# A change to a kernel

A Trainium2 kernel in Tile. Each change is traced through the code before it is run; then its result is given, and at the end why.

## The inputs

From the reference program:

~~~python
D_MODEL = 1024
BATCH = 1
SEQ = 512
DEPTH = 1
PLE_DIM = 256
MLA_HEADS = 8
QK_NOPE_DIM = 64
QK_ROPE_DIM = 32
V_HEAD_DIM = 64
Q_LORA_RANK = 384
KV_LORA_RANK = 256
ROPE_THETA = 10000.0
Q_BLOCK = 128
CONV_CHANNELS = 512
CONV_WIDTH = 31
MLA_WIDTH = MLA_HEADS * V_HEAD_DIM
D_MIX = MLA_WIDTH + CONV_CHANNELS
IN_PROJ_DIM = Q_LORA_RANK + KV_LORA_RANK + QK_ROPE_DIM + 2 * CONV_CHANNELS
D_FF = 2816
FFN_CONV_WIDTH = 3
NORM_EPS = 1e-6
DEPTH_2 = 2
N_A_LAYERS = DEPTH_2 // 2
N_B_LAYERS = DEPTH_2 - N_A_LAYERS
N_HEADS = 16
HEAD_DIM = 64
N_KV_GROUPS = 4
HEADS_PER_GROUP = N_HEADS // N_KV_GROUPS
D_FF_2 = 4 * D_MODEL
CONV_WIDTH_2 = 3
CMP_BLOCK = 32
CMP_STRIDE = 16
SEL_BLOCK = 64
SEL_TOP_N = 16
WINDOW = 512
PHI_HIDDEN = 256
N_BUCKETS = 32
MAX_DISTANCE = 128
EPS = 1e-6
NEG_INF = -1e30
FORCED_SCORE = 1e9
_drawn_inputs = setup_inputs
def setup_inputs(seed=0):
    out = dict(first_inputs(seed))
    for name, value in second_inputs(seed + 1).items():
        if name != "x":
            out[name + "_2"] = value
    return out
def setup_inputs(seed=0):
    import zlib
    import numpy as np
    out = dict(_drawn_inputs(seed))
    spreads = {}
    factors = {'g_q_a': 4.992,
     'g_kv_a': 3.269,
     'conv_b': 8.456,
     'conv_ln_b': 18.153,
     'ffn_dw_b': 8.0,
     'g_ple': 2.901,
     'kv_norm_2': 4.213,
     'cmp_pe_k_2': 8.0,
     'cmp_pe_v_2': 4.277,
     'conv_ln_g': 2.925}
    for name, (base, spread) in spreads.items():
        noise = np.random.default_rng([zlib.crc32(name.encode()), seed]).standard_normal(out[name].shape)
        drawn = base * np.exp(spread * noise) if base else spread * noise
        out[name] = __import__('jax').numpy.asarray(drawn.astype(out[name].dtype))
    for name, factor in factors.items():
        out[name] = (out[name] * factor).astype(out[name].dtype)
    return out
~~~

## The kernel

This version passes the check below. Parts that the changes do not touch are left out, as marked.

~~~python
import math
import numpy as np
import concourse.bass as bass
from concourse import mybir
FT = mybir.dt.float32
FR = mybir.dt.float32r
I32 = mybir.dt.int32
OP = mybir.AluOpType
AF = mybir.ActivationFunctionType
PSUM = bass.MemoryType.PSUM
T = 512
D = 1024
KT = D // 128
MH = 8
NH = 16
DFF1 = 2816
FT1 = DFF1 // 128
DFF2 = 4096
EPS = 1e-6
BIG = 1.0e30
CW = 31
ALL = slice(0, T)
HALVES = (slice(0, T // 2), slice(T // 2, T))
CHUNKS = ((0, 3), (3, 5), (5, 7), (7, 8))
_NEXT = [[("q", 0), ("q", 1)], [("k",)], [("v",)], []]
def _with_out(c):
    return [*_NEXT[:2], _NEXT[2] + [("p", c, 0, 4)], _NEXT[3] + [("p", c, 4, 8)]]
TASKS = [*_NEXT, *_with_out(0), *_with_out(1), [], [], [("p", 2, 0, 2)], [("p", 2, 2, 8)]]
PLACE = (2, 0, 0, 0) * 3 + (0, 0, 0, 0)
SPREAD = (0, 0, 8, 16, 24, 30, 30, 30, 30)
_COLS = [("g_mix_pre", 8), ("g_q_a", 3), ("g_kv_a", 2), ("conv_w", 4 * CW), ("conv_b", 4),
# ... lines 32 to 41 left out
NCOL = _n
def _vec(v):
    return np.asarray(v).reshape(-1, 128).T
def _units(w):
    w = np.asarray(w)
    k, m = w.shape
    return np.ascontiguousarray(
        w.reshape(k // 128, 128, m // 128, 128).transpose(2, 1, 0, 3).reshape(m // 128, 128, k))
def _unit(w):
    w = np.asarray(w)
    k, m = w.shape
    return np.ascontiguousarray(w.reshape(k // 128, 128, m).transpose(1, 0, 2).reshape(128, -1))
def _blocks(w):
    w = np.asarray(w)
    m = w.shape[1]
    a = w.reshape(4, 2, 128, m // 256, 2, 128).transpose(3, 4, 1, 2, 0, 5).reshape(m // 256, 2, 2, 128, 512)
    b = [a[:, i, j] for i, j in ((0, 0), (0, 1), (1, 1), (0, 0), (1, 0), (1, 0), (1, 1))]
    return np.ascontiguousarray(np.concatenate(b, 2))
def _buckets():
    dist = np.arange(T, dtype=np.int32)
    logd = np.log(np.maximum(dist, 1).astype(np.float32) / np.float32(16))
    large = 16 + (logd / np.float32(math.log(128 / 16)) * np.float32(16)).astype(np.int32)
    return np.where(dist < 16, dist, np.minimum(large, 31))
def _rope_consts():
    inv = np.float32(10000.0) ** (-np.arange(0, 32, 2, dtype=np.float32) / np.float32(32))
    r = np.zeros((128, 3), np.float32)
    for d in range(32):
        r[d] = (inv[d % 16], math.pi / 2, 1.0)
        r[32 + d] = (inv[d % 16], 0.0, -1.0 if d < 16 else 1.0)
    return r
def _pack(I):
    f = np.float32
    A = {}
# ... lines 75 to 78 left out
    rep = np.zeros((64, 128), f)
# ... lines 80 to 177 left out
def _body(tc, A, out):
    nc = tc.nc
    V, S, P, G = nc.vector, nc.scalar, nc.tensor, nc.gpsimd
    gp = tc.alloc_tile_pool(name="gp", bufs=1, reuse_waits="tile")
    wp = tc.alloc_tile_pool(name="wp", bufs=2, reuse_waits="tile")
    sp = tc.alloc_tile_pool(name="sp", bufs=2, reuse_waits="tile")
# ... lines 184 to 186 left out
    def psum_phase(name, **n):
        if ps[0] is not None:
            ps[0].release()
        ps[0] = tc.alloc_tile_pool(name=name, bufs=1, space=PSUM, reuse_waits="tile") if n else None
        banks.clear()
        banks.update(n)
    def pool(name, bufs=1, right=False):
        return tc.alloc_tile_pool(name=name, bufs=bufs, reuse_waits="tile",
                                  side="right" if right else "left")
    def temp_phase(name, right=True, at=None, **n):
        tp[:] = [at or pool(name, right=right), n]
    def scratch(tag):
        return tp[0].tile([128, T], FT, name=tag, bufs=tp[1][tag])
    def bank(tag):
        return ps[0].tile([128, T], FT, name=tag, bufs=banks[tag])
    x = [gp.tile([128, T], FT, name=f"x{k}") for k in range(KT)]
    cols = gp.tile([128, NCOL], FT, name="cols")
    nc.sync.dma_start(cols[:, :8], A["cols"][:, :8])
    nc.sync.dma_start(x[0], A["x"][0])
    ones = gp.tile([128, 1], FT, name="ones")
    V.memset(ones, 1.0)
    mhalf = gp.tile([128, 4], FT, name="mhalf")
    V.memset(mhalf, -0.5)
    warm = gp.tile([128, 4], FT, name="warm")
    S.activation(warm, mhalf, AF.Square)
    def col(name, i):
        c = _COL0[name] + i
        return cols[:, c:c + 1]
    def unit(src, gain=None, eng=V, pl=None, size=1024, bufs=(2, 2), dst=None, chunks=1):
        n = src.shape[-1]
        pl = pl or wp
        raw = pl.tile([128, size], FT, name="raw", bufs=bufs[0])[:, :n]
        for i in range(chunks):
            a = slice(i * n // chunks, (i + 1) * n // chunks)
            nc.sync.dma_start(raw[:, a], src[:, a])
        if gain is not None:
            r3 = raw.rearrange("p (k c) -> p k c", k=KT)
            c0 = _COL0[gain]
            G.tensor_tensor(r3, r3, cols[:, c0:c0 + KT, None].to_broadcast([128, KT, n // KT]), op=OP.mult)
        hi, lo = dst or (pl.tile([128, size], FR, name=w, bufs=bufs[1])[:, :n] for w in ("whi", "wlo"))
        for i in range(chunks):
            a = slice(i * n // chunks, (i + 1) * n // chunks)
            S.copy(hi[:, a], raw[:, a])
            eng.tensor_tensor(lo[:, a], raw[:, a], hi[:, a], op=OP.subtract)
        return hi, lo
    def split(src, h, l, scale=None, eng=None):
        if scale is None:
            S.copy(h, src)
            (eng or V).tensor_tensor(l, src, h, op=OP.subtract)
        else:
            S.activation(h, src, AF.Copy, scale=scale)
            V.scalar_tensor_tensor(l, src, scale, h, op0=OP.mult, op1=OP.subtract)
        return h, l
    def split_in(pl, tag, src, scale=None, bufs=None, eng=None):
        h = pl.tile([128, T], FR, name=tag + "h", bufs=bufs)
        l = pl.tile([128, T], FR, name=tag + "l", bufs=bufs)
        return split(src, h, l, scale, eng)
    def mm(acc, u, acts, m=128, c0=0, cols_=128, first=True, last=True, ts=None):
        hi, lo = u
        n = len(acts)
        if ts is not None:
            acc, acts = acc[:, ts], [(h[:, ts], l[:, ts]) for h, l in acts]
        for k, (h, l) in enumerate(acts):
            s = slice(k * cols_ + c0, k * cols_ + c0 + m)
            P.matmul(acc, hi[:, s], h, start=first and k == 0, stop=False)
            P.matmul(acc, hi[:, s], l, start=False, stop=False)
            P.matmul(acc, lo[:, s], h, start=False, stop=last and k == n - 1)
    def gemms(us, acts):
        accs = [bank("mm") for _ in us]
        return accs, [lambda a=a, u=u, ts=ts: mm(a, u, acts, ts=ts) for ts in HALVES for a, u in zip(accs, us)]
    def gemm(src, acts, u=None, tag="mm"):
        acc = bank(tag)
        mm(acc, u or unit(src), acts)
        return acc
    B11, B12, B21, B22, T1, T3, T2, T4 = range(8)
    def pair_sums(k, gain, pl, tpl):
        b, s = [pl.tile([128, 1024], FT, name=f"y{p}").rearrange("p (a t) -> p a t", a=4) for p in "hl"]
        for i in range(2):
            S.activation(b[:, 2 * i:2 * i + 2], x[k + i].rearrange("p (a t) -> p a t", a=2), AF.Copy,
                         scale=col(gain, k + i))
        V.tensor_tensor(s[:, 0], b[:, B11], b[:, B12], op=OP.subtract)
        V.tensor_tensor(s[:, 1], b[:, B22], b[:, B12], op=OP.subtract)
        V.scalar_tensor_tensor(s[:, 2], s[:, 0], -1.0, b[:, B22], op0=OP.mult, op1=OP.subtract)
        V.scalar_tensor_tensor(s[:, 3], s[:, 2], -1.0, b[:, B21], op0=OP.mult, op1=OP.subtract)
        return split(s, *(tpl.tile([128, 4, T // 2], FR, name=f"xt{k}{p}") for p in "hl"))
    def slots(tiles, sums):
        return [[p[:, ts] for p in t] for t in tiles for ts in HALVES] + [[p[:, i] for p in sums] for i in range(4)]
    def pair_units(src, pl):
        a, s = [wp.tile([128, 1024], FT, name="raw", bufs=2) for _ in range(2)]
        z = pl.tile([128, 512], FT, name="zraw")
        nc.sync.dma_start(s, src[:, 1024:2048])
        nc.gpsimd.dma_start(s, src[:, 2048:3072], accum_op=OP.add)
        nc.sync.dma_start(a, src[:, :1024])
        nc.sync.dma_start(z, src[:, 3072:])
        ua, us = [split(r, *(wp.tile([128, 1024], FR, name=w, bufs=2) for w in ("whi", "wlo"))) for r in (a, s)]
        uz = split(z, *(pl.tile([128, 512], FR, name=f"z{p}") for p in "hl"))
        uy = [pl.tile([128, 1024], FR, name=f"y{p}") for p in "hl"]
        a = a[:, 512:]
        V.tensor_tensor(z, s[:, 512:], z, op=OP.add)
        split(z, *(p[:, :512] for p in uy))
        V.tensor_tensor(a, z, a, op=OP.add)
        split(a, *(p[:, 512:] for p in uy))
        return ua, us, uy, uz
    def fast_pair(us, xps, pl, fill):
        ua, us_, uy, uz = us
        H = T // 2
        y1 = bank("y1")[:, :H]
        y4 = bank("mm")[:, :H]
        y2 = bank("mm")[:, :H]
        def prod(acc, u, c0, slot, first):
            hi, lo = u
            for j, xp in enumerate(xps):
                h, l = xp[slot]
                s = slice(c0 + 128 * j, c0 + 128 * j + 128)
                P.matmul(acc, hi[:, s], h, start=first and j == 0, stop=False, skip_group_check=True)
                P.matmul(acc, hi[:, s], l, start=False, stop=False, skip_group_check=True)
                P.matmul(acc, lo[:, s], h, start=False, stop=j == 3, skip_group_check=True)
        def copy(acc):
            t = pl.tile([128, H], FT, name="yc", bufs=4)
            S.copy(t, acc)
            return t
        prod(y1, ua, 0, B11, True)
        p1 = copy(y1)
        prod(y4, us_, 0, T1, True)
        p5 = copy(y4)
        prod(y2, ua, 512, B21, True)
        t1 = tmp()
        V.tensor_tensor(t1[:, :H], y2, p1, op=OP.add)
        prod(y1, uy, 0, T2, False)
        u2 = copy(y1)
        prod(y4, uy, 512, B22, False)
        V.tensor_tensor(t1[:, H:], y4, u2, op=OP.add)
        yield t1
        fill()
        prod(y1, us_, 512, T3, False)
        t2 = tmp()
        V.tensor_tensor(t2[:, H:], y1, p5, op=OP.add)
        fill()
        prod(y1, uz, 0, T4, False)
        S.copy(t2[:, :H], y1)
        yield t2
        fill()
        fill()
    class SumSq:
        def __init__(self, n, fast=False, whole=False):
            self.n, self.k, self.sum, self.last, self.fast = n, [0, 0], None, [None, None], fast
            self.whole = whole
        def add(self, src, ts=ALL):
            hs = [i for i in range(2) if ts in (ALL, HALVES[i])]
            k = self.k[hs[0]]
            if k == 0:
                self.sum = self.sum or scratch("ssq")
                S.activation(self.sum[:, ts], src[:, ts], AF.Square)
            else:
                s = scratch("sq")
                S.activation(s[:, ts], src[:, ts], AF.Square)
                if k < self.n - 1 or self.whole:
                    a = self.sum[:, ts]
                    (V if k >= self.n - 2 or self.fast else G).tensor_tensor(a, a, s[:, ts], op=OP.add)
                else:
                    for i in hs:
                        self.last[i] = s
            for i in hs:
                self.k[i] += 1
        def rstd(self, scale=None, ts=ALL):
            p = bank("t")
            b0, n = ts.start // 128, (ts.stop - ts.start) // 128
            for i in range(n):
                b = b0 + i
                tiles = [self.sum] if self.whole else [self.sum, self.last[b // 2]]
                for j, a in enumerate(tiles):
                    P.matmul(p[:, i:i + 1], a[:, b * 128:(b + 1) * 128], ones, start=j == 0, stop=a is tiles[-1])
            mv = sp.tile([128, 4], FT, name="mv")[:, :n]
            if scale is None:
                V.tensor_scalar(mv, p[:, :n], 1.0 / (128 * self.n), EPS, op0=OP.mult, op1=OP.add)
            else:
                scale = scale[:, b0:b0 + n]
                V.scalar_tensor_tensor(mv, p[:, :n], 1.0 / (128 * self.n), scale, op0=OP.mult, op1=OP.mult)
                V.tensor_tensor(mv, mv, scale, op=OP.mult)
                V.tensor_scalar(mv, mv, EPS, None, op0=OP.add)
            y = sp.tile([128, 4], FT, name="y")[:, :n]
            G.tensor_tensor(y, mv, mhalf[:, :n], op=OP.pow)
            a = sp.tile([128, 4], FT, name="a")[:, :n]
            V.tensor_tensor(a, mv, y, op=OP.mult)
            V.tensor_tensor(a, a, y, op=OP.mult)
            V.tensor_scalar(a, a, -0.5, 1.5, op0=OP.mult, op1=OP.add)
            r = sp.tile([128, 4], FT, name="r", bufs=4)[:, :n]
            V.tensor_tensor(r, y, a, op=OP.mult)
            if scale is not None:
                V.tensor_tensor(r, r, scale, op=OP.mult)
            return r
    def rows(c, p=None, ts=ALL):
        p = p or bank("t")
        for i in range((ts.stop - ts.start) // 128):
            a = ts.start + i * 128
            P.transpose(p[:, a:a + 128], c[:, i:i + 1].to_broadcast([128, 128]), ident)
        return p
    def row_tile(c, square=False):
        r = sp.tile([128, T], FT, name="R", bufs=2)
        S.activation(r, rows(c), AF.Square if square else AF.Copy)
        return r
    def rms(tiles, square=False):
        s = SumSq(len(tiles), whole=True)
        for t in tiles:
            s.add(t)
        c = s.rstd()
        return c, row_tile(c, square)
    def tmp():
        return scratch("tmp")
    def softmax(pl, passes, tab, gate, bufs):
        nm = pl.tile([128, 4], FT, name="nm", bufs=bufs)
        rs = pl.tile([128, 4], FT, name="rs", bufs=bufs)
        c = pl.tile([128, 4], FT, name="cf", bufs=bufs)
        w = [None] * 4
        pw = pl.tile([128, 1280], FT, name="pw", bufs=bufs)
# ... lines 402 to 423 left out
    def weigh(pl, w, vst, o, first, last):
        segs = ((0,), (1,), (2, 3)) if first else ((2, 3), (1,), (0,))
        for js in segs:
# ... lines 427 to 434 left out
            h = pl.tile([128, T], FR, name="pth", bufs=3)
            l = pl.tile([128, T], FR, name="ptl", bufs=3)
# ... lines 437 to 442 left out
    def fold(pl, o, dst, par, ts=ALL, copy=S.copy):
        t = pl.tile([128, T], FT, name="fold", bufs=1)
        a, b = (slice(0, 64), slice(64, 128)) if par == 0 else (slice(64, 128), slice(0, 64))
        copy(t[a, ts], o[b, ts])
        V.tensor_tensor(dst[a, ts], o[a, ts], t[a, ts], op=OP.add)
    def post_norm(src, F, gain, xg, scale=None, ts=ALL):
        for k in range(KT):
            t = tmp()[:, ts]
            V.scalar_tensor_tensor(t, src[k][:, ts], col(gain, k), F[:, ts], op0=OP.mult, op1=OP.mult)
            xk = x[k][:, ts]
            (V if k < 4 else G).tensor_tensor(xk, xk, t, op=OP.add)
            split(xk, xg[k][0][:, ts], xg[k][1][:, ts], scale and col(scale, k))
    def parts(pl, n, bufs=None):
        return [[pl.tile([128, T], FR, name=(f"xg{p}" if bufs else f"xg{k}{p}"), bufs=bufs) for p in "hl"]
                for k in range(n)]
    psum_phase("ps0", mm=6, t=2)
    mx = pool("mx")
    qa = [[mx.tile([128, T], FR, name=f"qa{c}{p}") for p in "hl"] for c in range(3)]
    kva = [[mx.tile([128, T], FR, name=f"kva{c}{p}") for p in "hl"] for c in range(2)]
    temp_phase("tp1", right=False, tmp=3, ssq=2, sq=3)
    cp = [mx.tile([128, CW - 1 + T], FT, name=f"cp{c}") for c in range(4)]
    rope = [mx.tile([128, T], FT, name=f"rope{par}") for par in range(2)]
    G.memset(rope[0][:64], 1.0)
    G.memset(rope[1][64:], 1.0)
    for c in range(4):
        G.memset(cp[c][:, :CW - 1], 0.0)
    xgp = pool("xg1", right=True)
    first = [unit(A["w_in"][0], chunks=2)]
    xg = []
    s1 = SumSq(KT, fast=True)
    for k in range(KT):
        if k > 0:
# ... lines 475 to 477 left out
        if k == 2:
            first.append(unit(A["w_in"][1]))
        h, l = (xgp.tile([128, T], FR, name=f"xg{k}{p}") for p in "hl")
        begin = S.activation(h, x[k], AF.Copy, scale=col("g_mix_pre", k))
        V.scalar_tensor_tensor(l, x[k], col("g_mix_pre", k), h, op0=OP.mult, op1=OP.subtract)
        xg.append((h, l))
    with tc.issue_after(begin.ins):
        for k in range(KT):
            s1.add(x[k])
    ident = gp.tile([128, 128], FT, name="ident")
    nc.sync.dma_start(ident, A["ident"])
    r1 = s1.rstd()
    R1 = row_tile(r1)
    mask = gp.tile([128, T], FT, name="mask")
    nc.sync.dma_start(mask, A["mask"])
    conv_y = [None] * 4
    def conv_taps(c, ks=range(CW - 1)):
        with tc.high_priority(offset=-5000):
            for k in ks:
                w = col("conv_w", c * CW + k)
                if c % 2 == 0:
                    t = mx.tile([128, T], FT, name="tap", bufs=2)
                    S.activation(t, cp[c][:, k:k + T], AF.Copy, scale=w)
                    G.tensor_tensor(conv_y[c], conv_y[c], t, op=OP.add)
                else:
                    V.scalar_tensor_tensor(conv_y[c], cp[c][:, k:k + T], w, conv_y[c], op0=OP.mult, op1=OP.add)
    def conv_in(c):
        pg = gemm(A["w_in"][2 * c], xg, first.pop(0) if first else None)
        pa = gemm(A["w_in"][2 * c + 1], xg, first.pop(0) if first else None)
        gt = tmp()
        V.tensor_tensor(gt, pg, R1, op=OP.mult)
        S.activation(gt, gt, AF.Sigmoid)
        V.tensor_tensor(gt, gt, R1, op=OP.mult)
        V.tensor_tensor(cp[c][:, CW - 1:], pa, gt, op=OP.mult)
        conv_y[c] = mx.tile([128, T], FT, name=f"cy{c}")
        S.activation(conv_y[c], cp[c][:, CW - 1:], AF.Identity, bias=col("conv_b", c),
                     scale=col("conv_w", c * CW + CW - 1))
# ... lines 515 to 518 left out
    posi = xgp.tile([64, T], I32, name="posi")
    nc.sync.dma_start(posi, bass.AP(tensor=A["pos"].tensor, offset=A["pos"].offset, ap=[[0, 64], [1, T]]))
    posf = xgp.tile([64, T], FT, name="posf")
    V.tensor_copy(posf, posi)
    rep = gp.tile([64, 128], FT, name="rep")
    nc.sync.dma_start(rep, A["rep"])
    MAGIC = 12582912.0
    C1 = 6.28125
# ... lines 527 to 529 left out
    n = xgp.tile([64, T], FT, name="rn")
# ... lines 531 to 537 left out
    V.tensor_scalar(tb, tb, ph, None, op0=OP.add)
    V.tensor_scalar(tb, tb, 3.1415925, -3.1415925, op0=OP.min, op1=OP.max)
    S.activation(tb, tb, AF.Sin)
    V.tensor_scalar(tb, tb, sg, None, op0=OP.mult)
    S.copy(rope[0][64:], tb)
    sk = SumSq(2)
    for c in range(2):
        acc = gemm(A["w_in"][8 + c], xg)
        sk.add(acc)
        split(acc, *kva[c], col("g_kv_a", c))
    ukr = unit(A["w_kr"])
    acc = bank("mm")
    mm(acc[:64], ukr, xg, m=64, cols_=64)
    kt_ = xgp.tile([64, T], FT, name="kr")
    V.tensor_tensor(kt_, acc[:64], rope[1][:64], op=OP.mult)
    V.tensor_tensor(kt_, kt_, R1[:64], op=OP.mult)
    prep = bank("mm")
    P.matmul(prep, rep, kt_, start=True, stop=True)
    krr = split_in(mx, "krr", prep)
    sq_ = SumSq(3)
    for c in range(3):
        acc = gemm(A["w_in"][10 + c], xg)
        sq_.add(acc)
        split(acc, *qa[c], col("g_q_a", c))
    ck = sk.rstd(r1)
    Fk = row_tile(ck)
    cq = sq_.rstd(r1)
    Fq = row_tile(cq)
    for par in range(2):
        V.scalar_tensor_tensor(rope[par], rope[par], -rope_sc, Fq, op0=OP.mult, op1=OP.mult)
# ... lines 568 to 570 left out
    psum_phase("ps1", mm=3, s=2, t=2, o=1)
    at = pool("at1", right=True)
    ukb = unit(A["w_kb"], dst=[at.tile([128, 1024], FR, name=f"ukb{p}") for p in "hl"])
    uvb = unit(A["w_vb"])
    vt = at.tile([128, 4, MH // 2, 192], FT, name="vt")
    G.memset(vt[:, :, :, 64:128], 0.0)
    for i in range(4):
        acc = bank("mm")
# ... lines 579 to 587 left out
    def weigh1(w, vst, o, par):
        for js in ((0,), (1,), (2, 3)):
# ... lines 590 to 592 left out
            for j in js:
                seg.append((j, n))
                for i in range(j, 4):
                    P.transpose(t[:, n:n + 128], w[i][:, 128 * j:128 * j + 128], ident)
                    n += 128
            p = at.tile([128, T], FT, name="pt", bufs=3)
            S.copy(p[:, :n], t[:, :n])
            for j, a in seg:
                P.matmul(o[:, 128 * j:], vst(j), p[:, a:a + 128 * (4 - j)], start=par == 0 and j == 0,
                         stop=par == 1 and j == 3)
    cs = []
    def conv_norm(part):
        if part == 0:
# ... lines 606 to 610 left out
            for i in range(4):
                P.matmul(p[:, i:i + 1], s12[:, i * 128:(i + 1) * 128], ones, start=True, stop=True)
            mu = sp.tile([128, 4], FT, name="mu")
            V.tensor_scalar(mu, p[:, :4], 1.0 / 512, None, op0=OP.mult)
            MU = tmp()
# ... lines 616 to 619 left out
        else:
            RL = tmp()
            S.copy(RL, rows(ss.rstd()))
            for c in range(4):
                V.tensor_tensor(conv_y[c], conv_y[c], RL, op=OP.mult)
                S.activation(conv_y[c], conv_y[c], AF.Silu, scale=col("conv_ln_g", c), bias=col("conv_ln_b", c))
                h = mx.tile([128, T], FR, name=f"cs{c}")
                l = mx.tile([128, CW - 1 + T], FR, name=f"cp{c}")
                cs.append(split(conv_y[c], h, l[:, :T]))
    ss = SumSq(4, whole=True)
    o1 = []
    accs = {}
    def start_out(m):
        with tc.high_priority(offset=-300):
            accs[m] = bank("mm")
            mm(accs[m], unit(A["w_o"][m][:, :384]), o1[:3], last=False)
    for hp in range(MH // 2):
        acc = bank("mm")
        mm(acc, ukb, kva, c0=128 * hp, cols_=512)
        ka = {}
        kf = at.tile([128, T], FT, name="kf", bufs=1)
        V.tensor_tensor(kf, acc, Fk, op=OP.mult)
        for par in range(2):
            a = slice(0, 64) if par == 0 else slice(64, 128)
            b = slice(64, 128) if par == 0 else slice(0, 64)
            kh = at.tile([128, T], FR, name="kh", bufs=4)
            kl = at.tile([128, T], FR, name="kl", bufs=4)
            split(kf[a], kh[a], kl[a], eng=G if hp else V)
            nc.sync.dma_start(kh[b].bitcast(FT), krr[0][b].bitcast(FT))
            nc.sync.dma_start(kl[b].bitcast(FT), krr[1][b].bitcast(FT))
            ka[par] = (kh, kl)
        o = bank("o")
        for par in range(2):
# ... lines 653 to 658 left out
            qf = at.tile([128, T], FT, name="qf", bufs=1)
            begin = V.tensor_tensor(qf, acc, tq[par], op=OP.mult)
            qh = at.tile([128, T], FR, name="qh", bufs=2)
            ql = at.tile([128, T], FR, name="ql", bufs=2)
# ... lines 663 to 676 left out
        accs[m] = bank("s")
# ... lines 678 to 680 left out
    e = [ep.tile([128, T], FT, name=f"e{k}") for k in range(KT)]
# ... lines 682 to 684 left out
    mix = [cv.tile([128, T], FT, name=f"mix{m}") for m in range(KT)]
    sm = SumSq(8)
    def mixed(m, acc, ts=ALL):
        S.copy(mix[m][:, ts], acc[:, ts])
        sm.add(mix[m], ts)
# ... lines 690 to 692 left out
    def halves_of(u):
        return [[w[:, 512 * i:512 * i + 512] for w in u] for i in range(2)]
# ... lines 695 to 698 left out
        accs[m] = bank(tag)
    F = []
    for ts, ms in zip(HALVES, ((4, 5, 6, 7), (6, 7, 4, 5))):
# ... lines 702 to 709 left out
    for k in range(2):
        t = cv.tile([128, T], FT, name="pin", bufs=2)
# ... lines 712 to 714 left out
    def embed(ms, pl):
        for m in ms:
            u = [pl.tile([128, 256], FR, name=f"up{p}", bufs=2) for p in "hl"]
            S.copy(e[m], gemm(None, pt, unit(A["w_ple_proj"][m], dst=u)))
    u0 = [unit(A[w][0]) for w in ("w_gate", "w_up")]
# ... lines 720 to 724 left out
    xg = parts(xgp, KT, 9)
# ... lines 726 to 728 left out
    u1 = [unit(A[w][1], dst=[up.tile([128, 1024], FR, name=f"{w}{p}") for p in "hl"], eng=G)
          for w in ("w_gate", "w_up")]
    acc0, steps = gemms(u0 + u1[:1], xg)
    F = rows(r, None, HALVES[1])
# ... lines 733 to 736 left out
    ahead = [acc0[:2], acc0[2:]]
# ... lines 738 to 740 left out
    dn = [ff.tile([128, T], FT, name=f"dn{k}") for k in range(KT)]
    def gate_up(f):
        return [gemm(A[w][f], xg) for w in ("w_gate", "w_up")]
    r2, R2 = rms(x)
    sd = SumSq(8)
    for ch in range(3):
        hid = []
        for f in range(8 * ch, min(8 * ch + 8, FT1)):
            pg, pu = ahead.pop(0) if f < 2 else gate_up(f)
            gpad = ff.tile([128, 2 + T], FT, name="gpad", bufs=2)
# ... lines 751 to 758 left out
            V.tensor_tensor(y, pu, y, op=OP.mult)
            hid.append(split_in(ff, "hid", y, bufs=10))
        for m in range(KT if ch < 2 else 3):
            acc = gemm(A[f"w_down{ch}"][m], hid)
            if ch == 0:
                S.copy(dn[m], acc)
# ... lines 765 to 769 left out
    for m in range(3, 8):
        dst = [ff.tile([128, 768], FR, name=f"ud{m}{p}") for p in "hl"] if m < 6 else None
        ud[m] = unit(A["w_down2"][m], dst=dst)
    acc = {m: bank("mm") for m in ud}
    F = []
    for ts, ms in zip(HALVES, (range(3, 8), (6, 7, *range(3, 6)))):
        for m in ms:
            mm(acc[m], ud[m], hid, ts=ts)
            V.tensor_tensor(dn[m][:, ts], acc[m][:, ts], dn[m][:, ts], op=OP.add)
            sd.add(dn[m], ts)
        r = sd.rstd(r2, ts)
        if ts is HALVES[0]:
            F.append(rows(r, None, ts))
    u0 = [unit(A["w_ple_gate"][m]) for m in range(2)]
    u1 = []
    embed(range(4, 8), ff)
    for m in range(2, 4):
        u1.append([unit(A["w_ple_gate"][m][:, 512 * i:512 * i + 512],
                        dst=[ff.tile([128, T], FR, name="hid" + p, bufs=10) for p in "hl"]) for i in range(2)])
    xg = parts(xgp, KT, 9)
    post_norm(dn, F[0], "g_ffn_post", xg, None, HALVES[0])
    ahead = [bank("mm") for _ in u0 + u1]
    def half(a, u, ts):
        if isinstance(u, list):
            mm(a, u[0], xg[:4], last=False, ts=ts)
            mm(a, u[1], xg[4:], first=False, ts=ts)
        else:
            mm(a, u, xg, ts=ts)
    F = rows(r, None, HALVES[1])
    post_norm(dn, F, "g_ffn_post", xg, None, HALVES[1])
    for ts in HALVES:
        for a, u in zip(ahead, u0 + u1):
            half(a, u, ts)
    for m in range(KT):
        se.add(e[m])
    RE = row_tile(se.rstd())
    ff.release()
    def gated(k, acc, e=e):
        t = tmp()
        S.activation(t, acc, AF.Sigmoid)
        V.scalar_tensor_tensor(e[k], e[k], col("g_ple", k), RE, op0=OP.mult, op1=OP.mult)
        V.tensor_tensor(t, t, e[k], op=OP.mult)
        V.tensor_tensor(x[k], x[k], t, op=OP.add)
    sx = SumSq(8, whole=True)
    for m in range(KT):
        gated(m, ahead.pop(0) if ahead else gemm(A["w_ple_gate"][m], xg))
        sx.add(x[m])
    r4 = sx.rstd()
    tp[0].release()
    ep.release()
    temp_phase("tp4", tmp=4, ssq=2, sq=3)
    md = pool("md", right=True)
    xg = parts(xgp, KT, 9)
    for k in range(KT):
        split(x[k], *xg[k], col("norm_mix0", k))
    R4 = row_tile(r4)
    R4s = row_tile(r4, square=True)
    hid = []
    for c in range(KT):
        pc = gemm(A["a_in"][8 + c], xg)
        pu = gemm(A["a_in"][16 + c], xg)
        pb = gemm(A["a_in"][c], xg)
        t = tmp()
        V.tensor_tensor(t, pc, R4s, op=OP.mult)
        gpad = md.tile([128, 2 + T], FT, name="gpad", bufs=2)
# ... lines 835 to 841 left out
        V.tensor_tensor(y, pb, y, op=OP.mult)
        hid.append(split_in(md, "hid", y, bufs=9))
    sx = SumSq(8, whole=True)
    for m in range(KT):
        acc = gemm(A["a_out"][m], hid)
        t = tmp()
        V.tensor_tensor(t, acc, R4, op=OP.mult)
        V.tensor_tensor(x[m], x[m], t, op=OP.add)
        sx.add(x[m])
    def mlp(l, md, xg, r, full, finished, ready=None, ahead=()):
        R = row_tile(r)
        sx = SumSq(8)
        sw = pool(f"sw{l}")
        tpl = pool(f"xt{l}")
        hids = [[None] * 4 for _ in range(8)]
        def hidden_tile(f, acc, op):
            t = tmp()
            V.scalar_tensor_tensor(t, acc, 0.0, R, op0=op, op1=OP.mult)
            S.activation(t, t, AF.Square)
            hids[f // 4][f % 4] = split_in(md, "hid", t, bufs=9)
        def unit2(c, m):
            return unit(A[f"mlp2_{l}_{c}"][m], pl=sw, size=512, bufs=(2, 3))
        def second(c, m):
            acc = gemm(None, hids[c], unit2(c, m))
            V.tensor_tensor(x[m], acc, x[m], op=OP.add)
        xps = [slots(xg[k:k + 2], pair_sums(k, f"norm_mlp{l}", sw, tpl)) for k in range(0, KT, 2)]
        for f in range(4):
            hidden_tile(f, ahead.pop(0) if ahead else gemm(A[f"mlp1_{l}"][f], xg), OP.max)
        for c in range(1, 8):
            fill = [(c - 1, m) for m in range(KT)]
            for p in range(2):
                us = pair_units(A[f"mlp1f_{l}"][2 * c + p], sw)
                for i, t in enumerate(fast_pair(us, xps, md, lambda: second(*fill.pop(0)))):
                    hidden_tile(4 * c + 2 * p + i, t, OP.min if i else OP.max)
        for m in range(full):
            second(7, m)
            if ready:
                ready(m, ALL)
            sx.add(x[m])
        ms = range(full, KT)
        us = {m: unit2(7, m) if m < KT - 1 else unit(A[f"mlp2_{l}_7"][m]) for m in ms}
        accs = {m: bank("mm") for m in ms}
        for ts, order in zip(HALVES, ([*ms], [*ms[-2:], *ms[:-2]])):
            for m in order:
                mm(accs[m], us[m], hids[7], ts=ts)
                V.tensor_tensor(x[m][:, ts], accs[m][:, ts], x[m][:, ts], op=OP.add)
                if ready:
                    ready(m, ts)
                sx.add(x[m], ts)
            finished(sx.rstd(ts=ts), ts)
        tpl.release()
        sw.release()
    xgp.release()
    xgp = pool("xg5")
    xg = parts(xgp, KT)
# ... lines 897 to 899 left out
    R5 = sp.tile([128, T], FT, name="R", bufs=2)
    def shared(m, ts):
        if m == len(xs):
            xs.append([xgp.tile([128, T], FR, name=f"xg{m}{p}") for p in "hl"])
        split(x[m][:, ts], *(p[:, ts] for p in xs[m]))
    def shared_norm(c, ts):
        S.copy(R5[:, ts], rows(c, None, ts)[:, ts])
    r5 = sx.rstd()
    psum_phase("ps2m", y1=2, mm=4, t=2)
    mlp(0, md, xg, r5, 4, shared_norm, shared)
    md.release()
    tp[0].release()
    b2 = pool("b2")
    at = pool("at2")
    def keys(g):
        acc = bank("mm")
        mm(acc, unit(A["w_k"][g], "kv_norm"), xs)
        f = at.tile([128, T], FT, name="pf", bufs=2)
        V.tensor_tensor(f, acc, R5, op=OP.mult)
        kk = []
        h, l = split_in(at, "st", f, bufs=1, eng=G)
        for b in range(2):
            kh = at.tile([128, T], FR, name="kh", bufs=4)
            kl = at.tile([128, T], FR, name="kl", bufs=4)
            for half in range(2):
                nc.sync.dma_start(kh[64 * half:64 * half + 64].bitcast(FT), h[64 * b:64 * b + 64].bitcast(FT))
                nc.sync.dma_start(kl[64 * half:64 * half + 64].bitcast(FT), l[64 * b:64 * b + 64].bitcast(FT))
            kk.append((kh, kl))
        return kk
    def values(g):
        acc = bank("mm")
        mm(acc, unit(A["w_v"][g], "kv_norm"), xs)
        f = at.tile([128, T], FT, name="pf", bufs=2)
        V.tensor_tensor(f, acc, R5, op=OP.mult)
        t = bank("t")
        for i in range(4):
            P.transpose(t[:, 128 * i:128 * i + 128], f[:, 128 * i:128 * i + 128], ident)
        v = at.tile([128, 4, 2, 128], FR, name="vt", bufs=2)
        split(t.rearrange("p (i b d) -> p i b d", i=4, b=2), v[:, :, :, :64], v[:, :, :, 64:])
        return v
    def queries(g, hp):
        acc = bank("mm")
        mm(acc, unit(A["w_q"][2 * g + hp], "norm_mix1"), xs)
        f = at.tile([128, T], FT, name="pf", bufs=2)
        V.scalar_tensor_tensor(f, acc, -0.125, R5, op0=OP.mult, op1=OP.mult)
        h, l = split_in(at, "st", f, bufs=1, eng=G)
        qs = []
        for par in range(2):
            a = slice(64 * par, 64 * par + 64)
            q = at.tile([128, T], FR, name="q", bufs=6)
            nc.sync.dma_start(q[:64].bitcast(FT), h[a].bitcast(FT))
            nc.sync.dma_start(q[64:].bitcast(FT), l[a].bitcast(FT))
            qs.append(q)
        return qs
    kc = [b2.tile([128, 608], FR, name=f"kc{i}") for i in range(2)]
    for t in kc:
        G.memset(t.bitcast(FT), 0.0)
    vz = b2.tile([128, 4, 4, 128], FR, name="vz")
    G.memset(vz.rearrange("p g a b -> p (g a b)").bitcast(FT), 0.0)
    gcol = b2.tile([128, 4, 48], FT, name="gcol")
    anyc = b2.tile([128, 16], FT, name="anyc")
    nc.scalar.dma_start(anyc, A["anyc"])
    maskc = b2.tile([128, T], FT, name="maskc")
    nc.scalar.dma_start(maskc, A["maskc"])
    cl = pool("cl", right=True)
    cm = pool("cm", right=True)
    def raw(s, accs):
        fh = cm.tile([128, 16, 4, 32], FR, name="fh" + s)
        fl = cm.tile([128, 16, 4, 32], FR, name="fl" + s)
# ... lines 969 to 973 left out
        for gp2 in range(2):
            acc = accs()
            r = cm.tile([128, T], FT, name="kvraw")
            V.tensor_tensor(r, acc, R5, op=OP.mult)
            for gg in range(2):
                g = 2 * gp2 + gg
                src = r[64 * gg:64 * gg + 64]
                for par in range(2):
                    for hf in range(2):
                        v = src[:, 16 * hf:16 * hf + 496].rearrange(
                            "p (n k two) -> p k n two", n=31, k=8)[:, :, :, par]
                        dh = fh[64 * par:64 * par + 64, 8 * hf:8 * hf + 8, g, :31]
# ... lines 986 to 989 left out
    def hidden(s, fh, fl, fill):
        acc = bank("s")
        for c in range(8):
            if fill and c % 2 == 0:
                fill.pop(0)()
            u = unit(A[f"phi_{s}1"][c], pl=cm, size=512, bufs=(4, 3))
            for k in range(2):
                h, l = [f[:, 2 * c + k].rearrange("p a b -> p (a b)") for f in (fh, fl)]
                w = slice(256 * k, 256 * k + 256)
                P.matmul(acc[:, :256], h, u[0][:, w], start=c == 0 and k == 0, stop=False)
                P.matmul(acc[:, :256], h, u[1][:, w], start=False, stop=False)
                P.matmul(acc[:, :256], l, u[0][:, w], start=False, stop=c == 7 and k == 1)
        f = cl.tile([128, 256], FT, name="hf")
        S.copy(f, acc[:, :256])
# ... lines 1004 to 1007 left out
        hh = cl.tile([128, 2, 128 * rep_], FR, name="hh" + s)
        hl = cl.tile([128, 2, 128 * rep_], FR, name="hl" + s)
        for m in range(2):
            b = cl.tile([128, 1], FT, name="peb", bufs=2)
            V.tensor_copy(b, t[:, 128 * m + 31:128 * m + 32])
            y = cl.tile([128, 128], FT, name="hy", bufs=2)
# ... lines 1014 to 1020 left out
    def gates():
        u = unit(A["w_g"], "norm_mix1")
        acc = bank("mm")
        mm(acc[:48], u, xs, m=48, cols_=48)
        f = at.tile([128, T], FT, name="pf", bufs=2)[:48]
        V.tensor_tensor(f, acc[:48], R5[:48], op=OP.mult)
        S.activation(f, f, AF.Sigmoid)
        p = bank("t")
        for i in range(4):
            P.transpose(p[:, 48 * i:48 * i + 48], f[:, 128 * i:128 * i + 128], ident[:48, :48])
        V.tensor_copy(gcol.rearrange("p a b -> p (a b)"), p[:, :192])
    ur = [unit(A["w_raw"][i], "kv_norm") for i in range(2)]
    ahead, steps = gemms(ur, xs)
# ... lines 1034 to 1044 left out
    acc = bank("mm")
# ... lines 1046 to 1050 left out
    acc = bank("mm")
# ... lines 1052 to 1064 left out
    cl.release()
    al = pool("al", right=True)
    aw = pool("aw", right=True)
    temp_phase("", at=al, ssq=1, sq=2)
    def compressed(g):
        tb = aw.tile([128, T], FT, name="tc", bufs=1)
        nc.sync.dma_start(tb, A["biasc"][g])
        V.tensor_tensor(tb, maskc, tb, op=OP.subtract)
        s = bank("s")
        for j in range(4):
            for e_ in range(2):
                a = 128 * g + 96 - 32 * j
                P.matmul(s, kc[e_][:, a:a + 128], qs[g][j], start=j + e_ == 0, stop=j + e_ == 4)
        V.tensor_tensor(tb, s, tb, op=OP.add)
        st = bank("t")
        for i in range(4):
            P.transpose(st[:, 128 * i:128 * i + 128], tb[:, 128 * i:128 * i + 128], ident)
        t3 = tb.rearrange("p (a n) -> p a n", n=32)
        s3 = st.rearrange("p (a n) -> p a n", n=32)
        nm = aw.tile([128, 16], FT, name="nmc", bufs=1)
        V.tensor_reduce(nm, s3, axis=mybir.AxisListType.X, op=OP.min)
        V.tensor_tensor(t3, s3, nm[:, :, None].to_broadcast([128, 16, 32]), op=OP.subtract)
        S.activation(tb, tb, AF.Exp, scale=-1.0)
        rs = nm
        V.tensor_reduce(rs, t3, axis=mybir.AxisListType.X, op=OP.add)
        V.reciprocal(rs, rs)
        V.tensor_tensor(rs, rs, anyc, op=OP.mult)
        gc = gcol[:, :, 12 * g:12 * g + 12].rearrange("p i (j b) -> p i j b", b=3)
        r4 = rs.rearrange("p (i j) -> p i j", i=4)
        V.tensor_tensor(r4, r4, gc[:, :, :, 0], op=OP.mult)
        V.tensor_tensor(t3, t3, rs[:, :, None].to_broadcast([128, 16, 32]), op=OP.mult)
        t = bank("t")
        for i in range(4):
            P.transpose(t[:, 128 * i:128 * i + 128], tb[:, 128 * i:128 * i + 128], ident)
        return split_in(aw, "pc", t, bufs=2)
    sx = SumSq(8)
    obs = []
    def project(c, m):
        acc = bank("mm")
        acts = obs[slice(*CHUNKS[c])]
        mm(acc, unit(A[f"b_o{c}"][m], eng=G), acts)
        V.tensor_tensor(x[m], acc, x[m], op=OP.add)
    def head(g, j, of):
        h = 4 * g + j
        tb = aw.tile([128, T], FT, name="tb", bufs=2)
        nc.sync.dma_start(tb, A["bias"][h])
        G.tensor_tensor(tb, mask, tb, op=OP.subtract)
        o = bank("o")
        place = PLACE[4 * g + j]
        def blocks(n):
            if n == place:
                for e_ in range(2):
                    P.matmul(o, vz[:, g, j, :], pcs[g][e_], start=n == 0 and e_ == 0, stop=n == 2 and e_ == 1)
        for b in range(2):
            blocks(b)
            k = kk[g][b]
            w = softmax(aw, ((qs[g][j], k[0]), (qs[g][j], k[1])), tb,
                        lambda i: gcol[:, i, 3 * h + 1 + b:3 * h + 2 + b], 3)
            weigh(aw, w, lambda jt: vt[g][:, jt, b, :], o, b == 0 and place > 0, b == 1 and place < 2)
        blocks(2)
        if h < NH - 1:
            fold(aw, o, of, j % 2)
        return o
    pcs[0] = compressed(0)
    for g in range(4):
        for j in range(4):
            if j % 2 == 0:
                of = aw.tile([128, T], FT, name="of", bufs=1)
            o = head(g, j, of)
            if j % 2 == 1:
                if g < 3 or j < 3:
                    obs.append(split_in(al, "ob", of, bufs=4, eng=G))
            with tc.high_priority(offset=-100):
                for f, *a in TASKS[4 * g + j]:
# ... lines 1139 to 1143 left out
                    else:
                        (kk if f == "k" else vt)[g + 1] = (keys if f == "k" else values)(g + 1)
            if g < 3 and j == 2:
                pcs[g + 1] = compressed(g + 1)
    psum_phase("ps4", y1=2, mm=4, t=2)
    last = unit(A["b_o_last"], eng=G)
    u0 = [unit(A["mlp1_1"][0], eng=G)]
    xg = parts(xgp, KT)
    obs.append([al.tile([128, T], FR, name=f"ob{p}", bufs=4) for p in "hl"])
    for ts in HALVES:
        fold(aw, o, of, 1, ts, copy=V.tensor_copy)
        h, l = (p[:, ts] for p in obs[-1])
        V.tensor_copy(h, of[:, ts])
        V.tensor_tensor(l, of[:, ts], h, op=OP.subtract)
    ahead = steps = None
    for ts in HALVES:
        for m in range(KT):
            acc = bank("t")
            mm(acc, last, obs[-1:], c0=128 * m, cols_=1024, ts=ts)
            xm = x[m][:, ts]
            V.tensor_tensor(xm, acc[:, ts], xm, op=OP.add)
            split(xm, *(p[:, ts] for p in xg[m]), col("norm_mlp1", m))
            sx.add(x[m], ts)
        if not ahead:
            ahead, steps = gemms(u0, xg)
        steps.pop(0)()
    r6 = sx.rstd()
    aw.release()
    al.release()
    at.release()
    b2.release()
    temp_phase("tp5", tmp=4, ssq=2, sq=3)
    md = pool("md5", right=True)
    def finish(c, ts):
        t = [md.tile([128, 2, T // 2], FT, name="hidh", bufs=9) for _ in range(4)]
        for k in range(KT):
            S.activation(t[k // 2][:, k % 2], x[k][:, ts], AF.Copy, scale=col("final_norm", k))
        RF = rows(c, None, ts)[:, ts]
        for k in range(KT):
            tk = t[k // 2]
            V.tensor_tensor(tk[:, k % 2], tk[:, k % 2], RF, op=OP.mult)
            if k % 2:
                (nc.scalar if k == 5 else nc.sync).dma_start(
                    out.rearrange("k p t -> p k t")[:, k - 1:k + 1, ts], tk)
    mlp(1, md, xg, r6, 4, finish, ahead=ahead)
    md.release()
    psum_phase("")
    tp[0].release()
    for p_ in (xgp, sp, wp, gp):
        p_.release()
def kernel(**inputs):
# ... lines 1195 to 1199 left out
    A = {n: nc.dram_tensor(n, a.shape, mybir.dt.from_np(a.dtype), kind="ExternalInput").ap()
         for n, a in arrays.items()}
    out = nc.dram_tensor("out_0_dram", (KT, 128, T), FT, kind="ExternalOutput").ap()
    with _tile.TileContext(nc, schedule_with_timeline_sim=True) as tc:
        _body(tc, A, out)
    r = _run(nc, [arrays], core_ids=[0])
# ... lines 1206 to 1208 left out
~~~

## The check

Each version is built for the chip and then run in the instruction-level simulator with its race detector on. The run must end, and the outputs must be finite and agree with the reference within bounds. A version can fail by a data race, a semaphore race, a deadlock, NaN or inf, wrong values, a read of memory that it has not written, or a refusal by the build. The simulator fills memory that was never written with NaN and refuses most reads of bytes that still belong to an earlier tile. Tile gives a tile its slot at its first write; tiles of one tag take their slots in the order in which the code first writes them, while other ready work may be reordered; a deadlock over slots is found when the kernel is built.

## Change 1, to the kernel above

~~~diff
--- before.py
+++ after.py
@@ -551,14 +551,14 @@
     kt_ = xgp.tile([64, T], FT, name="kr")
     V.tensor_tensor(kt_, acc[:64], rope[1][:64], op=OP.mult)
     V.tensor_tensor(kt_, kt_, R1[:64], op=OP.mult)
-    prep = bank("mm")
-    P.matmul(prep, rep, kt_, start=True, stop=True)
-    krr = split_in(mx, "krr", prep)
     sq_ = SumSq(3)
     for c in range(3):
         acc = gemm(A["w_in"][10 + c], xg)
         sq_.add(acc)
         split(acc, *qa[c], col("g_q_a", c))
+    prep = bank("mm")
+    P.matmul(prep, rep, kt_, start=True, stop=True)
+    krr = split_in(mx, "krr", prep)
     ck = sk.rstd(r1)
     Fk = row_tile(ck)
     cq = sq_.rstd(r1)
@@ -848,47 +848,69 @@
         V.tensor_tensor(t, acc, R4, op=OP.mult)
         V.tensor_tensor(x[m], x[m], t, op=OP.add)
         sx.add(x[m])
-    def mlp(l, md, xg, r, full, finished, ready=None, ahead=()):
-        R = row_tile(r)
-        sx = SumSq(8)
+    def mlp(l, md, xg, sx, full, finished, ready=None, ahead=()):
         sw = pool(f"sw{l}")
         tpl = pool(f"xt{l}")
         hids = [[None] * 4 for _ in range(8)]
-        def hidden_tile(f, acc, op):
+        def half_unit(src, dst=None):
+            return unit(src, pl=sw, size=512, bufs=(2, 3), dst=dst)
+        def first(f):
+            acc = bank("mm")
+            for i in range(2):
+                mm(acc, half_unit(A[f"mlp1_{l}"][f][:, 512 * i:512 * i + 512]), xg[4 * i:4 * i + 4],
+                   first=i == 0, last=i == 1)
+            return acc
+        def pair_weights(c, p):
+            return pair_units(A[f"mlp1f_{l}"][2 * c + p], sw)
+        accs = [ahead.pop(0) if ahead else first(f) for f in range(2)]
+        R = row_tile(sx.rstd())
+        us = pair_weights(1, 0)
+        def finished_tile(f, acc, op):
             t = tmp()
             V.scalar_tensor_tensor(t, acc, 0.0, R, op0=op, op1=OP.mult)
             S.activation(t, t, AF.Square)
             hids[f // 4][f % 4] = split_in(md, "hid", t, bufs=9)
-        def unit2(c, m):
-            return unit(A[f"mlp2_{l}_{c}"][m], pl=sw, size=512, bufs=(2, 3))
         def second(c, m):
-            acc = gemm(None, hids[c], unit2(c, m))
+            acc = bank("mm")
+            mm(acc, half_unit(A[f"mlp2_{l}_{c}"][m]), hids[c])
             V.tensor_tensor(x[m], acc, x[m], op=OP.add)
+        for f in range(2):
+            finished_tile(f, accs[f], OP.max)
         xps = [slots(xg[k:k + 2], pair_sums(k, f"norm_mlp{l}", sw, tpl)) for k in range(0, KT, 2)]
-        for f in range(4):
-            hidden_tile(f, ahead.pop(0) if ahead else gemm(A[f"mlp1_{l}"][f], xg), OP.max)
+        for f in range(2, 4):
+            finished_tile(f, first(f), OP.max)
         for c in range(1, 8):
-            fill = [(c - 1, m) for m in range(KT)]
+            fill = [(c - 1, m) for m in range(KT if c < 7 else full)]
             for p in range(2):
-                us = pair_units(A[f"mlp1f_{l}"][2 * c + p], sw)
-                for i, t in enumerate(fast_pair(us, xps, md, lambda: second(*fill.pop(0)))):
-                    hidden_tile(4 * c + 2 * p + i, t, OP.min if i else OP.max)
+                for i, t in enumerate(fast_pair(us or pair_weights(c, p), xps, md,
+                                                lambda: fill and second(*fill.pop(0)))):
+                    finished_tile(4 * c + 2 * p + i, t, OP.min if i else OP.max)
+                us = None
+        sx = SumSq(8)
         for m in range(full):
             second(7, m)
             if ready:
                 ready(m, ALL)
             sx.add(x[m])
         ms = range(full, KT)
-        us = {m: unit2(7, m) if m < KT - 1 else unit(A[f"mlp2_{l}_7"][m]) for m in ms}
+        us = {}
+        for m in ms:
+            dst = m > full and [wp.tile([128, 1024], FR, name=w, bufs=2) for w in ("whi", "wlo")]
+            us[m] = [half_unit(A[f"mlp2_{l}_{c}"][m], dst and [d[:, 512 * i:512 * i + 512] for d in dst])
+                     for i, c in enumerate((6, 7))]
         accs = {m: bank("mm") for m in ms}
+        r = []
         for ts, order in zip(HALVES, ([*ms], [*ms[-2:], *ms[:-2]])):
             for m in order:
-                mm(accs[m], us[m], hids[7], ts=ts)
+                for i, u in enumerate(us[m]):
+                    mm(accs[m], u, hids[6 + i], first=i == 0, last=i == 1, ts=ts)
                 V.tensor_tensor(x[m][:, ts], accs[m][:, ts], x[m][:, ts], op=OP.add)
                 if ready:
                     ready(m, ts)
                 sx.add(x[m], ts)
-            finished(sx.rstd(ts=ts), ts)
+            r.append(sx.rstd(ts=ts))
+        for i, ts in enumerate(HALVES):
+            finished(r[i], ts)
         tpl.release()
         sw.release()
     xgp.release()
@@ -904,9 +926,8 @@
         split(x[m][:, ts], *(p[:, ts] for p in xs[m]))
     def shared_norm(c, ts):
         S.copy(R5[:, ts], rows(c, None, ts)[:, ts])
-    r5 = sx.rstd()
     psum_phase("ps2m", y1=2, mm=4, t=2)
-    mlp(0, md, xg, r5, 4, shared_norm, shared)
+    mlp(0, md, xg, sx, 5, shared_norm, shared)
     md.release()
     tp[0].release()
     b2 = pool("b2")
@@ -1146,8 +1167,8 @@
             if g < 3 and j == 2:
                 pcs[g + 1] = compressed(g + 1)
     psum_phase("ps4", y1=2, mm=4, t=2)
-    last = unit(A["b_o_last"], eng=G)
-    u0 = [unit(A["mlp1_1"][0], eng=G)]
+    last = unit(A["b_o_last"], dst=[aw.tile([128, 1280], FR, name="pw", bufs=3)[:, :1024] for _ in range(2)])
+    u0 = [unit(A["mlp1_1"][m]) for m in range(2)]
     xg = parts(xgp, KT)
     obs.append([al.tile([128, T], FR, name=f"ob{p}", bufs=4) for p in "hl"])
     for ts in HALVES:
@@ -1167,7 +1188,7 @@
         if not ahead:
             ahead, steps = gemms(u0, xg)
         steps.pop(0)()
-    r6 = sx.rstd()
+        steps.pop(0)()
     aw.release()
     al.release()
     at.release()
@@ -1185,7 +1206,7 @@
             if k % 2:
                 (nc.scalar if k == 5 else nc.sync).dma_start(
                     out.rearrange("k p t -> p k t")[:, k - 1:k + 1, ts], tk)
-    mlp(1, md, xg, r6, 4, finish, ahead=ahead)
+    mlp(1, md, xg, sx, 5, finish, ahead=ahead)
     md.release()
     psum_phase("")
     tp[0].release()
~~~

### Trace

1. The hunks, in diff order.
 - Prologue: `prep = bank("mm")`, its matmul and `krr = split_in(mx, "krr", prep)` move after the three `qa` gemms. Touches PSUM tag `mm` (6 in ps0) and mx tags `krrh`/`krrl`.
 - `mlp` head: takes `sx`. Adds `half_unit` (sw tags `raw`, `whi`, `wlo`, size 512, bufs 2 and 3), `first` and `pair_weights`. Calls `sx.rstd()` inside, and calls `us = pair_weights(1, 0)` before `xps`.
 - `mlp` loops: fill for c=7 has `full` entries, and `us or pair_weights(c, p)` is used.
 - `mlp` tail: `ms` run chunks 6 and 7 together, with `dst` from wp for m > full. Both `rstd` calls come before both `finished` calls.
 - mlp(0): `r5` removed, `full` is 5.
 - Before mlp(1): `last` goes to two aw `pw` tiles, `u0` has two units, and two steps are popped per half.
 - `r6` removed, and mlp(1) gets `sx` with `full` 5.

2. Prologue move. Does anything read `krr` or hold a bank too long? `krr` is first read in the `hp` loop (`krr[0][b]`), after both positions. `kt_` is in xgp as `kr`, and the printed lines show no second tile of that name. `prep` is one more `mm` tile in turn, and the three `qa` accumulators before it are consumed by `sq_.add` and `split`. It closes.

3. `first(f)`. The source slice is 512 columns, so `n` = 512. `mm` takes four acts at `k * 128`, giving columns 0 to 511. `first=i == 0` sets start only on the first matmul of the first half, and `last=i == 1` stops at the end. Acts `xg[0:4]` pair with columns 0:512 and `xg[4:8]` with 512:1024. The arithmetic is that of the full unit.

4. Late `sx.rstd()` in mlp(1). The `SumSq` tiles come from `temp_phase("", at=al, ssq=1, sq=2)`, so `self.sum` and `self.last` lie in `al`, while `al.release()` now comes in the code before the matmuls that read them. Does a later tile overwrite them?
 - Right-hand tiles that follow are tp5 (`tmp`) and md5 (`hidh`, `hidl`, `yc`).
 - The first four `tmp` tiles are written with `R` as an operand in `finished_tile`, and the `hid` tiles follow from them. `R` comes from the `rstd` matmuls, so these writes follow the reads by data.
 - `yc` does not read `R`. A tile's release depends on all of its accessors, so a later tile over those bytes waits for the late matmul as well.
 - A read after a pool's release already has a printed instance: `fold(aw, o, of, 1, ts, ...)` reads `o` after `psum_phase("ps4", ...)` has released that bank's pool.
 No race follows from the printed lines. Some reliance on the builder's handling of releases remains.

5. `us = pair_weights(1, 0)`, which calls `pair_units(A[...][2], sw)`. The tiles it takes are:
 - wp: `raw` twice, `whi` twice and `wlo` twice, all bufs 2.
 - sw: `zraw`, `zh`, `zl`, and `uy = [pl.tile([128, 1024], FR, name=f"y{p}") for p in "hl"]`, that is tags `yh` and `yl`.
 No `bufs` is given for `uy`, so the pool's count holds: `sw = pool(f"sw{l}")` with `def pool(name, bufs=1, ...)`. Each of `yh` and `yl` has one slot.

6. Who else uses `yh` and `yl` in sw? `pair_sums(k, gain, pl, tpl)` has `b, s = [pl.tile([128, 1024], FT, name=f"y{p}")...]`. The call is `pair_sums(k, f"norm_mlp{l}", sw, tpl)`, so `pl` is the same sw. The dtype differs but the tag is the name, and both are 4096 bytes per partition. The two uses share the single slot.

7. Order before the change: `xps` was built first, with four turns k = 0, 2, 4, 6 of `b`/`s`. Each was released once `split(s, ...)` had filled `xt{k}h`/`xt{k}l` in tpl. Only then did `pair_units` take `yh`/`yl` in the c loop. No holder waited on a later one.

8. Order after the change, in mlp(0), by hand:
 - `accs` for f=0,1; `R`; then `pair_weights(1, 0)`. `split(z, *(p[:, :512] for p in uy))` is the first write of `uy`, and takes the one slot of `yh` and of `yl`.
 - `xps`, k=0: `S.activation(b[:, 0:2], x[0]...)` is the first write of the second `yh` tile. `V.tensor_tensor(s[:, 0], ...)` is that of the second `yl` tile. Both need `uy` released.
 - The last readers of `uy` are `prod(y1, uy, 0, T2, False)` and `prod(y4, uy, 512, B22, False)`, in the first trip c=1, p=0 of `fast_pair`.
 Could the second `yh` tile get its slot ahead of `uy`? Tiles of one tag are first written in the order in which the code writes them, and `uy` comes first. The scheduler cannot swap them.

9. Do those readers need `pair_sums`? In `prod`, `for j, xp in enumerate(xps)` reads `xp[slot]` for all four pairs. `slots` puts the `sums` planes at indices 4 to 7, and T2 is index 6 (`B11, B12, B21, B22, T1, T3, T2, T4 = range(8)`). So `prod(y1, uy, 0, T2, ...)` reads plane 2 of `xt0h`, `xt2h`, `xt4h`, `xt6h` and their `l` halves. Those are written by `split(s, ...)` in `pair_sums`, with `s` the second to fifth tiles of tag `yl`.
 The cycle is: slot `yl` for `s` waits for the release of `uy[1]`; that release waits for `prod(y1, uy, 0, T2)`; that matmul waits for `xt0`; `xt0` waits for `s`. Slot `yh` has the same cycle through `b`. No engine choice or reordering breaks it, since each link is data or tag order.

10. Does an earlier fault stop the build? The wp side of the hoist is two `raw`, two `whi` and two `wlo` tiles in two slots each. `first(2)` and `first(3)` use sw, so they need no wp slot. In sw, `raw` 512 with bufs 2 and `whi`/`wlo` with bufs 3 are the sizes that `unit2` used before, so sw does not grow.

11. Tail. For m=5, `dst` is False, so `unit` takes sw tiles: two of three slots. For m=6,7 the halves go to slices of wp `whi`/`wlo`, two slots for two values of m. `hids[6]` and `hids[7]` are eight of nine `hid` slots, and the last chunk-7 tile (number 31) takes the slot of number 22, in chunk 5. Chunk 6 is summed by `second(6, m)` for m=0..4 in the fill and for m=5..7 here, once each. `fill and second(...)` stops after five of eight calls. It closes.

12. Before mlp(1): each `pw` slot is 1280 words, cut to 1024. The tag has three slots and two are taken. `gemms(u0, xg)` makes four steps, two per half, in half order, so two pops per half match. `mm` holds 2 of 4 banks. In mlp(1), `ahead.pop(0)` gives both and the list is then empty; `first(2)` and `first(3)` follow. mlp(1) meets the cycle of step 9 again.

13. Weighing. The late `rstd` of step 4 closes on the release rule. The `yh`/`yl` cycle in sw is certain on every schedule, and it is met in mlp(0), when slots are assigned. The forecast is a deadlock over slots, found when the kernel is built.

Verdict before the run: it deadlocks (chance of passing: 3 in 100).

### Result

The version deadlocked.

~~~text
DeadlockException: Deadlock detected!
Tile yh_7251 (needed by I-7253, InstActivation from kernel.py::265) is waiting for a slot of tag 'yh' (without tag= or offset=, a tile's tag is its name) of pool 'sw0' (bufs=1); all of that tag's slots are held by yh_7229.
Tile zraw_7802 (needed by I-7806, InstDMACopy from kernel.py::280) is waiting for a slot of tag 'zraw' (without tag= or offset=, a tile's tag is its name) of pool 'sw0' (bufs=1); all of that tag's slots are held by zraw_7582.
Tile raw_7801 (needed by I-7803, InstDMACopy from kernel.py::277) is waiting for a slot of tag 'raw' (without tag= or offset=, a tile's tag is its name) of pool 'wp' (bufs=2); all of that tag's slots are held by raw_7580, raw_7581.
Tile zh_7595 (needed by I-7597, InstTensorCopy from kernel.py::234) is waiting for a slot of tag 'zh' (without tag= or offset=, a tile's tag is its name) of pool 'sw0' (bufs=1); all of that tag's slots are held by zh_7225.
Tile whi_7587 (needed by I-7589, InstTensorCopy from kernel.py::234) is waiting for a slot of tag 'whi' (without tag= or offset=, a tile's tag is its name) of pool 'wp' (bufs=2); all of that tag's slots are held by whi_7217, whi_7221.
Tile raw_7721 (needed by I-7722, InstDMACopy from kernel.py::221) is waiting for a slot of tag 'raw' (without tag= or offset=, a tile's tag is its name) of pool 'sw0' (bufs=2); all of that tag's slots are held by raw_7561, raw_7687.
Tile whi_7563 (needed by I-7565, InstTensorCopy from kernel.py::229) is waiting for a slot of tag 'whi' (without tag= or offset=, a tile's tag is its name) of pool 'sw0' (bufs=3); all of that tag's slots are held by whi_7469, whi_7503, whi_7543.
If the tiles on a line above must be live at the same time, raise bufs= for their tag or give some of them another tag.
  line 1224, in kernel: with _tile.TileContext(nc, schedule_with_timeline_sim=True) as tc:
~~~

## Trying a fix

Step 9 found it: in 'sw0', with bufs=1, yh_7251 is the `b` of `pair_sums`, needed by activation I-7253, and the holder yh_7229 is `uy[0]`. The sums must take the slots first; moving the hoisted call below `xps` does that without new space.

~~~diff
--- before.py
+++ after.py
@@ -865,5 +865,4 @@
         accs = [ahead.pop(0) if ahead else first(f) for f in range(2)]
         R = row_tile(sx.rstd())
-        us = pair_weights(1, 0)
         def finished_tile(f, acc, op):
             t = tmp()
@@ -878,4 +877,5 @@
             finished_tile(f, accs[f], OP.max)
         xps = [slots(xg[k:k + 2], pair_sums(k, f"norm_mlp{l}", sw, tpl)) for k in range(0, KT, 2)]
+        us = pair_weights(1, 0)
         for f in range(2, 4):
             finished_tile(f, first(f), OP.max)
~~~

All four `b`/`s` turns now precede `uy`, and each ends with its own `split`, so `yh` and `yl` move on in both `mlp` calls. The weights are still taken before `first(2)` and `first(3)`, which draw only on sw and thus leave the two wp slots alone. No tile grows. The remaining risk is what the deadlock hid: the statistics read after `al.release()` and the two-chunk tail. Both close on the printed lines. Chance of passing: 87 in 100.

The patched version passed the check.

The pass confirms the new order of `yh` and `yl` in both `mlp` calls, and with it the released-pool read and the two-chunk tail, though none of these was tested alone; the patched version was not run on a chip. The patch cures the fault. It gives up placing `pair_weights(1, 0)` ahead of the pair sums and keeps it ahead of `first(2)`. Sums first is not a must: separate names for the sums would also break the cycle, given space.

## Why change 1 failed

The deciding rule comes from the check's text: tiles of one tag are first written in the order in which the code writes them. With one slot, the earlier tile's last reader may then not need anything made from a later tile of that tag. Before the change, `pair_units` stood in the c loop, after `xps`, so all four turns of `b` and `s` had ended before `uy` took the slots.

On a chip. The build stops while the instructions are being ordered, so no program exists and nothing reaches a chip.

The trace in hindsight. The forecast was right, with the right cause. Steps 5 to 9 decided it.

Step 4 is incomplete: "Right-hand tiles that follow are tp5 (`tmp`)" leaves out tags `ssq` and `sq`, since the call is `temp_phase("tp5", tmp=4, ssq=2, sq=3)`. Their first use is the later `SumSq(8)`. Step 4 also rested partly on how the builder handles a released pool. The patched version keeps that late `sx.rstd()` and passed, which settles the doubt for the check.

The other counts hold: 31 − 9 = 22 lies in chunk 5, five of the eight fill calls for c=7 do work, and `gemms` makes four steps. The patched version keeps those lines as well.

That mlp(1) would meet the same cycle was not shown by a run; the message names only `sw0` among the `sw` pools.

To carry over. When a weight prefetch is hoisted above other work, list every tag it takes in its pool, and check whether a tag with too few slots for both uses (here `bufs=1`) is shared by name with a producer that now comes later in the code and that the prefetched tile's last reader needs.
